# A change to a kernel

A Trainium2 kernel in raw Bass. Each change is traced through the code before it is run; then its result is given, and at the end why.

## The inputs

From the reference program:

~~~python
D_MODEL = 1024
BATCH = 1
SEQ = 256
DEPTH = 2
GRID_W = 64
CTX_LEN = 256
N_MIXERS = 2
N_HEADS = 16
N_KV_HEADS = 4
HEAD_DIM = D_MODEL // N_HEADS
GROUP = N_HEADS // N_KV_HEADS
Q_DIM = N_HEADS * HEAD_DIM
KV_DIM = N_KV_HEADS * HEAD_DIM
WINDOW = 128
BLOCK = 128
ROPE_THETA = 10000.0
ROPE_QUARTER = HEAD_DIM // 4
CONV_WIDTH = 3
D_FF = 2816
N_MOD = 9
RMS_EPS = 1e-6
NEG_INF = -1e30
HALF_STEP = 0.5
DEPTH_2 = 1
HEAD_DIM_2 = 64
ROPE_DIM = HEAD_DIM_2 // 4
ROPE_THETA_2 = 500000.0
NORM_EPS = 1e-6
ATTN_SCALE = HEAD_DIM_2 ** -0.5
NSA_HEADS = 8
NSA_GROUPS = 2
NSA_REP = NSA_HEADS // NSA_GROUPS
CMP_LEN = 32
CMP_STRIDE = 16
CMP_HIDDEN = 256
SEL_BLOCK = 64
SEL_TOPN = 8
WINDOW_2 = 512
WIN_QBLOCK = 128
NSA_QCHUNK = 64
MOBA_HEADS = 8
MOBA_BLOCK = 256
MOBA_TOPK = 3
MOBA_QCHUNK = 16
PAD_MULT = 256
D_FF_2 = ((-(-8 * D_MODEL // 3)) + 255) // 256 * 256
PLE_DIM = 256
IN_COLS = sum(IN_SPLITS)
IN_CUTS = tuple(int(c) for c in np.cumsum(IN_SPLITS)[:-1])
def setup_inputs(seed=0):
    out = dict(first_inputs(seed))
    for name, value in second_inputs(seed + 1).items():
        if name != "x":
            out[name + "_2"] = value
    return out
def setup_inputs(seed=0):
    import zlib
    import numpy as np
    out = dict(_drawn_inputs(seed))
    spreads = {}
    factors = {'attn_sink': 8.0,
     'nsa_q_gain_2': 7.18,
     'nsa_kc_gain_2': 8.0,
     'nsa_ks_gain_2': 8.0,
     'nsa_kw_gain_2': 8.0,
     'nsa_pe_k_2': 8.0,
     'nsa_pe_v_2': 3.951,
     'moba_q_gain_2': 7.178,
     'moba_k_gain_2': 8.0,
     'g_ple_2': 3.98}
    for name, (base, spread) in spreads.items():
        noise = np.random.default_rng([zlib.crc32(name.encode()), seed]).standard_normal(out[name].shape)
        drawn = base * np.exp(spread * noise) if base else spread * noise
        out[name] = __import__('jax').numpy.asarray(drawn.astype(out[name].dtype))
    for name, factor in factors.items():
        out[name] = (out[name] * factor).astype(out[name].dtype)
    return out
~~~

## The kernel

This version passes the check below. Parts that the changes do not touch are left out, as marked.

~~~python
from collections import namedtuple
from contextlib import ExitStack
import concourse.bass as bass
from concourse import mybir
F32 = mybir.dt.float32
F32R = mybir.dt.float32r
I32 = mybir.dt.int32
ALU = mybir.AluOpType
ACT = mybir.ActivationFunctionType
P = 128
D = 1024
NC = D // P
S = 256
# ... lines 14 to 16 left out
HID = max(FFN_HALVES)
assert sum(FFN_HALVES) * P == D_FF
N_MOD = 9
HD = 64
# ... lines 21 to 31 left out
X, Z = 0, 1
# ... lines 33 to 36 left out
def weight_units():
    units, first = [], {}
    def phase(name, ul, elems, src=None, at=0, cols=COLS[X]):
        first[name] = len(units)
# ... lines 41 to 81 left out
UNITS, FIRST = weight_units()
COUNT = {name: sum(u.phase == name for u in UNITS) for name in FIRST}
def phase_units(*names):
    return [u for name in names for u in range(FIRST[name], FIRST[name] + COUNT[name])]
# ... lines 86 to 108 left out
def build(nc, t, out, vec_at):
    pe, dve, act, sp, pool = nc.tensor, nc.vector, nc.scalar, nc.sync, nc.gpsimd
    mem = ExitStack()
    def sb(name, shape, dt=F32, stack=None):
        return (stack or mem).enter_context(nc.sbuf_tensor(name, list(shape), dt))
    def sem(name):
        return nc.alloc_semaphore(name)
# ... lines 116 to 119 left out
    ident, ones, head_ones, swap1 = (mats[:, j, :] for j in range(4))
# ... lines 121 to 126 left out
    sq = sb("sq", [P, 2, T2])
    ssum = sb("ssum", [P, 2, T2])
    tok = sb("tok", [P, 9])
    stats = sb("stats", [P, 5, 64])
# ... lines 131 to 137 stand in the diff
    ring = [gate_tmp[:, 0, :], gate_tmp[:, 1, :], prod[:, 0, :], prod[:, 1, :]]
    pair_slots = [gate_tmp, prod]
    b1 = ExitStack()
    h1 = [sb(f"h{j}", [P, NC, T2], F32R, b1) for j in range(2)]
# ... lines 142 to 150 stand in the diff
    kv_raw = sb("kv_raw", [P, 8 * S], F32, apart)
    sb("skip1", [P, NC, T2], F32, apart)
    q_raw = sb("q_raw", [P, NC, S], F32, apart)
    apart.close()
    hid1 = [sb(f"hid{j}", [P, HID, T2], F32R, b1) for j in range(2)]
# ... lines 156 to 182 left out
    dump = ps_s[:, 2:4, :].rearrange("p a n -> p (a n)")
# ... lines 184 to 212 left out
    def vec(name, j=0, n=1):
        a = vec_at[name] + j
        return vecs[:, a:a + n]
# ... lines 216 to 244 left out
    BESIDE = {
# ... lines 246 to 300 left out
    att1 = attention_plan(items1, hid1, 0, 0, [ps_g[:, 0:2, :]],
                          [gate_tmp[:], sq[:], q_flat[:, 0], q_flat[:, 1]],
                          [ps_s[:, 2:4, :], ps_g[:, 2:4, :]], [prod[:], ssum[:]])
    att2 = attention_plan(items2, hid2, len(items1) // 2, NC, [ps_g[:, 0:2, :]],
                          [t_[:, :, n:n + S] for n in (0, S) for t_ in (gate_tmp, sq)],
# ... lines 306 to 313 left out
    consts_in = sem("consts_in")
    x_in, ctx_in = sem("x_in"), sem("ctx_in")
    band_in, rope1_in = sem("band_in"), sem("rope1_in")
    p_there = sem("p_there")
# ... lines 318 to 334 stand in the diff
    ab_made = sem("ab_made")
    n_mult, n_shift, n_high, n_low, o_scaled, o_mult, o_added = (
        [sem(f"{n}_{s}") for s in "xz"]
        for n in ("n_mult", "n_shift", "n_high", "n_low", "o_scaled", "o_mult", "o_added"))
# ... lines 339 to 344 left out
        sem(n) for n in ("i_scores", "i_top", "i_max", "i_exp", "i_total", "i_sum", "i_normed", "i_turned", "i_copied",
                         "i_out", "i_half", "i_kept", "i_sink"))
    gn_hi, gn_lo = sem("gn_hi"), sem("gn_lo")
    roots_kept, gates_made, rooted, shift_kept, prod_made = (
        sem(n) for n in ("roots_kept", "gates_made", "rooted", "shift_kept", "prod_made"))
# ... lines 350 to 353 left out
        sem(n) for n in ("br_logits", "br_rooted", "br_sig", "br_turned", "br_copied", "br_made"))
    r_square, r_summed, r_var, r_std, r_rows, r_spread, r_normed = (
        sem(n) for n in ("r_square", "r_summed", "r_var", "r_std", "r_rows", "r_spread", "r_normed"))
    r_swapped, r_cos, r_sin, r_rotated = (sem(n) for n in ("r_swapped", "r_cos", "r_sin", "r_rotated"))
    c_first, c_hidden, c_turned, c_hid_c, c_second = (
        sem(n) for n in ("c_first", "c_hidden", "c_turned", "c_hid_c", "c_second"))
    kc_copied, vc_copied, kc_squared, kc_summed, kc_var, kc_std, kc_step, kc_swapped, kc_made = (
        sem(n) for n in ("kc_copied", "vc_copied", "kc_squared", "kc_summed", "kc_var", "kc_std", "kc_step",
                         "kc_swapped", "kc_made"))
    merge_a, merge_sum, merge_hi, merge_lo = (sem(n) for n in ("merge_a", "merge_sum", "merge_hi", "merge_lo"))
    p_hi, p_lo = sem("p_hi"), sem("p_lo")
    pair_mult, pair_added = sem("pair_mult"), sem("pair_added")
# ... lines 366 to 388 stand in the diff
            for g in MOD_OF.get(u - 3, ()):
                if g >= N_FIRST + 2:
                    sp.wait_ge(mod_step, 2 * (g - N_FIRST - 1))
                sp.dma_start(mod_raw[g % 2][:], t["w_mod"][g]).then_inc(mod_in[g % 2], 16)
        for pair in range(NC // 2):
            two = slice(2 * pair, 2 * pair + 2)
            sp.wait_ge(pair_added, pair + 1)
            sp.dma_start(out[:, two, :], x[:, two, 0:S]).then_inc(stored, 16)
        sp.wait_ge(stored, 16 * (NC // 2))
# ... lines 398 to 413 stand in the diff
        def sums(r, s):
            if r == 0:
                pe.wait_ge(consts_in, 48)
            pe.wait_ge(sq_added[s], added_ahead(r + 1, s))
            summed = [pair_of(ssum, s)[:, a, :] for a in range(2)]
# ... lines 419 to 421 left out
            for j in range(2):
                for n, part in enumerate(summed):
                    mm = pe.matmul(ps_s[:, s, S + j:S + j + 1], part[:, j * P:(j + 1) * P],
                                   ones[:, 0:1], start=(n == 0), stop=(n == len(summed) - 1))
            mm.then_inc(sums_done[s], 1)
        def spread_out(r, s):
            pe.wait_ge(rstd_made[s], r + 1)
            for j in range(2):
                mm = pe.matmul(ps_s[:, s, j * P:(j + 1) * P],
                               tok[:, 4 * s + 2 + j:4 * s + 3 + j].to_broadcast([P, P]), ident, start=True, stop=True)
            mm.then_inc(spread[s], 1)
# ... lines 433 to 437 left out
        def feature_unit(u, acts, kc, mt, ready=None, beside=None, one_bank=False):
            w = [w_[u % 2][:, 0:kc * mt * P].rearrange("p (k n) -> p k n", k=kc) for w_ in (w_hi, w_lo)]
            cs = SHIFTED if UNITS[u].phase[:3] == "gu3" else UNITS[u].cols
            for half in range(2):
# ... lines 442 to 444 left out
                for m in range(mt):
                    for k in range(half * kc // 2, (half + 1) * kc // 2):
# ... lines 447 to 450 left out
                        for n, (wp, ap) in enumerate(PARTS):
                            at = own_bank(u)[:, m, :] if one_bank else ps_g[:, 2 * (u % 2) + m, cs]
                            mm = pe.matmul(at, w[wp][:, k, m * P:(m + 1) * P], acts[ap][:, k, cs],
                                           start=(k == 0 and n == 0 and not (one_bank and m)),
                                           stop=(k == kc - 1 and n == 2 and (m == mt - 1 or not one_bank)))
                mm.then_inc(half_done if half == 0 else unit_done, 1)
        def token_unit(u, acts, beside=None):
# ... lines 458 to 460 left out
            for i in range(UNITS[u].cols.start // P, UNITS[u].cols.stop // P):
                for k in range(NC):
                    if beside is not None:
                        beside(i * NC + k)
                    for n, (wp, ap) in enumerate(PARTS):
                        mm = pe.matmul(ps_g[:, 2 * (u % 2) + i // 2, S * (i % 2):S * (i % 2) + S],
                                       acts[ap][:, k, i * P:(i + 1) * P], w[wp][:, k, :],
                                       start=(k == 0 and n == 0), stop=(k == NC - 1 and n == 2))
                    if k == NC // 2 - 1 and (i + 1) * P == UNITS[u].cols.stop:
                        mm.then_inc(half_done, 1)
            mm.then_inc(unit_done, 1)
        def feature_phase(name, acts, kc, mt, ready=None, beside=None):
            for n, u in enumerate(phase_units(name)):
                feature_unit(u, acts, kc, mt, ready if n == 0 else None,
                             None if beside is None else lambda at, n=n: beside(n, at))
        def root_at(i, sums_i, spread_i):
            def beside(n, at):
                if (n, at) == sums_i:
                    sums(sum_in(i), X)
                if (n, at) == spread_i:
                    spread_out(sum_in(i), X)
            return beside
        def norms_at(s, o, sums_o, spread_o, i, sums_i, spread_i):
            def beside(n, at):
                if (n, at) == sums_o:
                    sums(sum_out(o), s)
                if (n, at) == spread_o:
                    spread_out(sum_out(o), s)
                if (n, at) == sums_i:
                    sums(sum_in(i), s)
                if (n, at) == spread_i:
                    spread_out(sum_in(i), s)
# ... lines 493 to 518 left out
        def conv():
# ... lines 520 to 523 left out
            feature_phase("conv_outx", hid1, NC, 2, lambda k: pe.wait_ge(half_lo, b + k // 2 + 1))
# ... lines 525 to 531 left out
        def attention(a):
# ... lines 533 to 540 left out
            def turn_probs(t_):
# ... lines 542 to 544 left out
                for h in range(2):
                    it = a.items[2 * t_ + h]
                    pe.wait_ge(i_normed, 2 * (a.b + t_) + h + 1)
                    for k in range(-(-it.n // P)):
                        w = min(P, it.n - k * P)
                        mm = pe.transpose(a.turned[t_ % banks][0:w, h, k * P:(k + 1) * P],
                                          a.scores[t_ % len(a.scores)][:, h, k * P:k * P + w], ident)
                mm.then_inc(i_turned, 1)
            def outputs(t_):
# ... lines 554 to 559 left out
                for k in range(last):
                    for h in range(2):
                        it = a.items[2 * t_ + h]
                        mm = pe.matmul(ps_s[it.half * HD:(it.half + 1) * HD, a.closed[2 * t_] % 2,
# ... lines 564 to 566 left out
                mm.then_inc(i_out, 1)
# ... lines 568 to 599 left out
        def branch_matmuls():
            pe.wait_ge(gn_lo, 1)
            for k in range(NC):
                for n, (wp, ap) in enumerate(PARTS):
                    mm = pe.matmul(ps_s[0:24, 2, 0:S], gn[wp][:, k * 24:(k + 1) * 24], h2[ap][:, k, :],
                                   start=(k == 0 and n == 0), stop=(k == NC - 1 and n == 2))
            mm.then_inc(br_logits, 1)
        def branch_turn():
            pe.wait_ge(br_sig, 1)
            for qt in range(2):
                mm = pe.transpose(ps_s[:, 3, qt * 24:(qt + 1) * 24], gate_t[:, qt * P:(qt + 1) * P], ident[0:24, 0:24])
            mm.then_inc(br_turned, 1)
        def sum_rows(pairs):
            for pair in pairs:
                pe.wait_ge(r_square, pair + 1)
                for j in (2 * pair, 2 * pair + 1):
                    g = 32 * (j % 4)
                    mm = pe.matmul(ps_s[g:g + 32, 0, 0:S], to_row[:, j // 4, :],
                                   ring[pair % 4][:, S * (j % 2):S * (j % 2) + S],
                                   start=(j < 4), stop=(j + 4 >= NT))
            mm.then_inc(r_summed, 1)
        def compress(kv):
# ... lines 622 to 625 left out
            for jp in range(16):
                g = 32 * (jp % 4)
                mm = pe.matmul(ps_s[g:g + 32, 1, 0:S], flat[:, kv, jp, :], compress_w(kv, jp),
                               start=(jp < 4), stop=(jp >= 12))
            mm.then_inc(c_first, 1)
        BANKS = (2, 3, 0)
        def spread_rows(pairs, normed_before):
# ... lines 633 to 635 left out
            for n, pair in enumerate(pairs):
                for j in (2 * pair, 2 * pair + 1):
                    mm = pe.matmul(ps_s[:, BANKS[n], S * (j % 2):S * (j % 2) + S], from_row[:, j, :], rows[:],
                                   start=True, stop=True)
                mm.then_inc(r_spread, 1)
# ... lines 641 to 647 left out
        def turn_hidden():
            pe.wait_ge(c_hidden, 2)
            for kv in range(2):
                for m in range(2):
                    a = 30 * (2 * kv + m)
                    mm = pe.matmul(ps_s[:, 1, a:a + 30], hid_t[:, kv, m * P:(m + 1) * P], vec("add_groups", 0, 30),
                                   start=True, stop=True)
            mm.then_inc(c_turned, 1)
        def compress_second():
# ... lines 657 to 661 left out
            for g in range(2):
                for m in range(2):
                    mm = pe.matmul(ps_s[0:15, 1, S + g * HD:S + (g + 1) * HD], hid_c[:, 1, m, g * 15:g * 15 + 15],
                                   vec("cw2_v", m * HD, HD), start=(m == 0), stop=(m == 1))
            mm.then_inc(c_second, 1)
# ... lines 667 to 714 left out
        def up_phase():
            for u in phase_units("w_up"):
                w = [w_[u % 2][:].rearrange("p (k n) -> p k n", k=NC) for w_ in (w_hi, w_lo)]
                for src in range(2):
# ... lines 719 to 723 left out
                    for m in range(2):
                        for k in range(4):
                            for n, (wp, ap) in enumerate(PARTS):
                                mm = pe.matmul(ps_g[:, 2 * (u % 2) + m, src * S:(src + 1) * S],
                                               w[wp][:, 4 * src + k, m * P:(m + 1) * P], hid2[ap][:, 4 * src + k, :],
                                               start=(k == 0 and n == 0), stop=(k == 3 and n == 2))
                    mm.then_inc(half_done if src == 0 else unit_done, 1)
        def ple():
# ... lines 732 to 735 left out
            for pair in range(NC // 2):
                for m in (2 * pair, 2 * pair + 1):
                    for k in range(2):
                        for n, (wp, ap) in enumerate(PARTS):
                            mm = pe.matmul(proj[pair][:, S * (m % 2):S * (m % 2) + S], w[wp][:, k, m * P:(m + 1) * P],
                                           p_r[ap][:, k, :], start=(k == 0 and n == 0), stop=(k == 1 and n == 2))
                if pair == 2:
                    mm.then_inc(half_done, 1)
            mm.then_inc(unit_done, 1)
            root = root_at(8, (0, 2), (0, 14))
            for u in phase_units("ple_gate"):
                feature_unit(u, h2, NC, 2, normed(8, X) if UNITS[u].ul == 0 else None,
                             lambda at, n=UNITS[u].ul: root(n, at), one_bank=True)
        sums(sum_in(0), X)
        first_mods()
        ffn(0, 0, h1, hid1)
        conv()
        ffn(1, 2, h1, hid1)
        ffn(2, 3, h1, hid1)
        attn_layer()
        rstd(sum_out(4), X)
        ffn(3, 5, h1, hid1)
# ... lines 758 to 760 left out
        feature_phase("w_out", h2, NC, 2, lambda k: pe.wait_ge(merge_lo, k // 2 + 1))
        ffn(4, 7, h3, hid2)
        ple()
    def vector_program():
# ... lines 765 to 794 stand in the diff
                cols = slice(n * half, (n + 1) * half)
                dve.wait_ge(hi_made, 2 * u + n + 1)
                dve.tensor_tensor(w_lo[u % 2][:, cols], w_raw[u % 2][:, cols], w_hi[u % 2][:, cols].bitcast(F32),
                                  ALU.subtract).then_inc(lo_made, 1)
        def low_split(u):
            low_half(u, 0)
            low_half(u, 1)
        def low_ahead(u):
            low_half(u + 3, 0)
        def low_put_off(u):
            if grows(u + 2):
                low_ahead(u - 1)
            low_half(u + 2, 1)
            low_ahead(u)
        def mod_products(g):
# ... lines 810 to 812 left out
            if n:
                dve.wait_ge(mod_step, 2 * n - 1)
            product(w, g, X, dump).then_inc(mod_step, 1)
            product(w, g, Z, w).then_inc(mod_step, 1)
        def root(r, s):
            var, rstd = tok[:, 4 * s:4 * s + 2], tok[:, 4 * s + 2:4 * s + 4]
            dve.wait_ge(sums_done[s], r + 1)
            dve.tensor_scalar(var, ps_s[:, s, S:S + 2], 1.0 / D, EPS, ALU.mult, ALU.add).then_inc(var_made[s], 1)
# ... lines 821 to 824 left out
        def mods_there(layer, k):
            needed = 2 * ((layer * N_MOD + k + 1) * NC - N_FIRST)
            if needed > 0:
                dve.wait_ge(mod_step, needed)
        def root_out(o, s):
# ... lines 830 to 834 left out
            if o == 4:
# ... lines 836 to 839 left out
                dve.tensor_tensor(h1[1][:, :, shift_cols], mod_at(layer, k)[:, :, 0:1].to_broadcast([P, NC, 2]),
                                  h1[0][:, :, shift_cols].bitcast(F32), ALU.subtract).then_inc(shift_lo, 1)
# ... lines 842 to 846 left out
        def scale_in(i):
# ... lines 848 to 870 left out
        def in_mult(i, s, p):
            if p == 0:
                dve.wait_ge(spread[s], sum_in(i) + 1)
            if p >= 2:
                dve.wait_ge(n_low[s], 4 * i + p - 1)
            dve.tensor_tensor(slot(p, s), x[:, 2 * p:2 * p + 2, COLS[s]], spread_of(s),
                              ALU.mult).then_inc(n_mult[s], 1)
        def in_low(i, s, h, p):
            two = slice(2 * p, 2 * p + 2)
            dve.wait_ge(n_high[s], 4 * i + p + 1)
            dve.tensor_tensor(h[1][:, two, COLS[s]], slot(p, s), h[0][:, two, COLS[s]].bitcast(F32),
                              ALU.subtract).then_inc(n_low[s], 1)
# ... lines 883 to 900 left out
        def beside(code, o, i, s, h):
            if "v" in code:
                root_out(o, s)
            out_pairs(o, s, [int(c) for c in code if c.isdigit()])
            if "V" in code:
                root_in(i, s)
            for p in range(4):
                if "abcd"[p] in code:
                    in_pair(i, s, h, p)
# ... lines 910 to 914 left out
        def turn_of(u, hid=None, keep_off=False):
# ... lines 916 to 919 left out
            if ph[:3] in ("gu3", "gu4"):
# ... lines 921 to 923 left out
                if ph[2] == "3":
                    dve.tensor_copy(stats[:, j, 0:2], ps_g[:, 2 * j:2 * j + 2, S]).then_inc(shift_kept, 1)
                    dve.wait_ge(shift_kept, ROOTED[u] + 1)
                dve.tensor_tensor(gate_tmp[:, j, cs], ps_g[:, 2 * j, cs], roots, ALU.mult).then_inc(rooted, 1)
                dve.tensor_tensor(prod[:, j, cs], ps_g[:, 2 * j + 1, cs], roots, ALU.mult).then_inc(evac, 1)
# ... lines 929 to 952 left out
            elif ph == "dn4a" or ph[:2] == "dn" and ph[3] == "b":
# ... lines 954 to 957 left out
                dve.tensor_tensor(d, d, ps_g[:, 2 * j, cs], ALU.add).then_inc(evac, 1)
            elif ph == "w_out":
                d = x[:, 2 * ul:2 * ul + 2, 0:S]
                dve.wait_ge(unit_done, u + 1)
                dve.tensor_tensor(d, d, ps_g[:, 2 * j:2 * j + 2, 0:S], ALU.add).then_inc(evac, 1)
# ... lines 963 to 1001 left out
        def window(us, codes, o, i, s, hid=None):
            beside(codes[0], o, i, s, h1)
            for u, code in zip(us, codes[1:], strict=True):
                turn_of(u, hid)
                beside(code, o, i, s, h1)
                low_ahead(u)
# ... lines 1008 to 1075 left out
        def attn_layer():
# ... lines 1077 to 1095 left out
            dve.tensor_scalar(vec("neg_sink", 0, 16), vec("sink", 0, 16), -1.0, None, ALU.mult).then_inc(neg_made, 1)
# ... lines 1097 to 1133 left out
        BANKS = (2, 3, 0)
# ... lines 1135 to 1155 left out
        def projections():
# ... lines 1157 to 1203 left out
            dve.scalar_tensor_tensor(kc, kc, vec("kc_gain"), kc_tmp, ALU.mult, ALU.mult).then_inc(kc_step, 1)
# ... lines 1205 to 1246 left out
        def ple():
# ... lines 1248 to 1251 left out
            for u in phase_units("ple_gate"):
                ul = UNITS[u].ul
                two = slice(2 * ul, 2 * ul + 2)
# ... lines 1255 to 1261 left out
                low_half(u + 2, 1)
                low_ahead(u)
        def split_p():
            dve.wait_ge(p_hi, 1)
            dve.tensor_tensor(p_r[1][:], p_in, p_r[0][:].bitcast(F32), ALU.subtract).then_inc(p_lo, 1)
        def last_of(name):
            return phase_units(name)[-1]
# ... lines 1269 to 1291 stand in the diff
        window(phase_units("conv_cux"), BESIDE["cux"], 0, 1, Z)
        turns(phase_units("conv_cuz"))
        dve.wait_ge(conv_step, 2 * len(CONV))
        turns(phase_units("conv_b"), hid1)
        turns(phase_units("conv_outx"))
        window(phase_units("conv_outz"), BESIDE["outz"], 1, 2, X)
        window(phase_units("gu1ax"), BESIDE["gux"], 1, 2, Z, hid1)
        ffn_units(1, hid1)
        window(phase_units("dn1bz"), BESIDE["dnz"], 2, 3, X)
        window(phase_units("gu2ax"), BESIDE["gux"], 2, 3, Z, hid1)
        ffn_units(2, hid1)
        window(phase_units("dn2bz"), BESIDE["dnz"], 3, 4, X)
# ... lines 1304 to 1313 left out
        ffn_units(3, hid1, last_off=True)
# ... lines 1315 to 1332 left out
    def scalar_program():
        def high_half(u, n):
            if u < len(UNITS):
                half = UNITS[u].elems // 2
                cols = slice(n * half, (n + 1) * half)
                if n == 0:
                    act.wait_ge(raw_in[u % 2], 16 * (u // 2 + 1))
                if u >= 2:
                    act.wait_ge(half_done if n == 0 and not grows(u) else unit_done, u - 1)
                act.activation(w_hi[u % 2][:, cols], w_raw[u % 2][:, cols], ACT.Copy).then_inc(hi_made, 1)
        def high_split(u):
            high_half(u, 0)
            high_half(u, 1)
        def high_ahead(u):
            high_half(u + 3, 0)
        def high_put_off(u):
            if grows(u + 2):
                high_ahead(u - 1)
            high_half(u + 2, 1)
            high_ahead(u)
        def squares(r, s, p, src):
            if p == 0 and r:
                act.wait_ge(sums_done[s], r)
            into = pair_of(ssum if p == 0 else sq, s)
            if p == 3 and r in LAST_APART[s] and r % 2 == 0:
                into = last_squares(r, s)
            elif p >= 2:
                act.wait_ge(sq_added[s], added_ahead(r, s) + p - 1)
# ... lines 1361 to 1381 stand in the diff
            act.activation(var, var, ACT.Sqrt).then_inc(std_made[s], 1)
        def sqrt_ready():
            act.activation(tok[:, 8:9], tok[:, 8:9], ACT.Sqrt)
        def scaled(o, s, p):
            if p >= 2:
                act.wait_ge(o_added[s], 4 * o + p - 1)
            for a in range(2):
                ins = act.activation(slot(p, s)[:, a, :], y[:, 2 * p + a, COLS[s]], ACT.Copy,
# ... lines 1390 to 1401 left out
            squares(sum_out(o) + 1, s, p, x)
            if p < 2:
                scaled(o, s, p + 2)
# ... lines 1405 to 1411 stand in the diff
                for a in range(2):
                    c = 2 * p + a
                    ins = act.activation(slot(p, s)[:, a, :], slot(p, s)[:, a, :], ACT.Identity,
                                         bias=mod_at(layer, k)[:, c, s:s + 1], scale=ab[:, 0, c, s:s + 1])
                ins.then_inc(n_shift[s], 1)
                act.wait_ge(n_shift[s], 4 * i + p + 1)
            act.activation(h[0][:, 2 * p:2 * p + 2, COLS[s]], slot(p, s), ACT.Copy).then_inc(n_high[s], 1)
        def unrooted_high(i, p):
            for c in (2 * p, 2 * p + 1):
                ins = act.activation(UNROOTED[i][0][:, c, 0:S], x[:, c, 0:S], ACT.Copy, scale=unrooted_scale(i, c))
            ins.then_inc(n_high[X], 1)
        def pairs_beside(code, o, i, s, h):
# ... lines 1424 to 1428 left out
            for p in range(4):
                if "abcd"[p] in code:
# ... lines 1431 to 1436 left out
        def beside(code, o, i, s, h):
            root_beside(code, o, i, s, False)
            pairs_beside(code, o, i, s, h)
# ... lines 1440 to 1445 left out
        def back_and_in(o, i):
            sqrt_ready()
            if i == 5:
                layer, k, n = IN[5]
                act.activation(h1[0][:, :, shift_cols], mod_at(layer, k)[:, :, 0:1].to_broadcast([P, NC, 2]),
                               ACT.Copy).then_inc(shift_hi, 1)
# ... lines 1452 to 1465 left out
        def turn_of(u, hid=None, keep_off=False):
# ... lines 1467 to 1474 left out
            elif ph[:3] == "gu4":
                act.wait_ge(rooted, ROOTED[u] + 1)
                act.activation(gate_tmp[:, j, cs], gate_tmp[:, j, cs], ACT.Silu).then_inc(gate_made, 1)
            elif ph[:2] == "gu" or ph[:7] == "conv_cu":
# ... lines 1479 to 1481 left out
                act.activation(gate_tmp[:, j, cs], ps_g[:, 2 * j, cs],
                               ACT.Silu if ph[:2] == "gu" else ACT.Copy).then_inc(gate_made, 1)
            elif ph[:2] == "dn" and ph[3] == "a" and ph != "dn4a":
                act.wait_ge(unit_done, u + 1)
                act.activation(y[:, ul, cs], ps_g[:, 2 * j, cs], ACT.Copy).then_inc(evac, 1)
            elif ph[:8] == "conv_out" or ph == "attn_o":
                act.wait_ge(unit_done, u + 1)
                act.activation(y[:, 2 * ul:2 * ul + 2, cs], ps_g[:, 2 * j:2 * j + 2, cs],
                               ACT.Copy).then_inc(evac, 1)
            elif ph[:7] == "attn_kv":
                act.wait_ge(unit_done, u + 1)
                if ul == 0:
                    act.activation(k_raw[:, :, cs], ps_g[:, 2 * j:2 * j + 2, cs], ACT.Copy).then_inc(evac, 1)
                else:
                    act.activation(v_tok1[:, 2 * s:2 * s + 2, :], ps_g[:, 2 * j + s, :].rearrange("p (a n) -> p a n", a=2),
                                   ACT.Copy).then_inc(evac, 1)
# ... lines 1498 to 1501 left out
            elif ph == "attn_q":
                act.wait_ge(unit_done, u + 1)
                act.activation(q_raw[:, 2 * ul:2 * ul + 2, :], ps_g[:, 2 * j:2 * j + 2, 0:S],
                               ACT.Copy).then_inc(evac, 1)
# ... lines 1506 to 1524 left out
            if ph[:2] == "gu":
# ... lines 1526 to 1529 left out
                act.activation(hid[0][:, ul, cs], prod[:, j, cs], ACT.Copy).then_inc(half_hi, 1)
            elif ph[:7] == "conv_cu":
                act.wait_ge(evac, u + 1)
                act.activation(y[:, ul, cs], wide[:, j, s, 1:S + 1], ACT.Copy,
                               scale=vec("conv_w", NC + ul)).then_inc(conv_mid, 1)
            elif ph == "conv_b":
                act.wait_ge(evac, u + 1)
                act.activation(hid[0][:, 2 * ul:2 * ul + 2, :], prod[:], ACT.Copy).then_inc(half_hi, 1)
# ... lines 1538 to 1550 left out
        def window(us, codes, o, i, s, hid=None):
            if "v" in codes[0] + codes[1]:
                sqrt_ready()
            beside(codes[0], o, i, s, h1)
            for u, code in zip(us, codes[1:], strict=True):
                turn_of(u, hid)
                root_beside(code, o, i, s, True)
                pairs_beside(code, o, i, s, h1)
                high_ahead(u)
        def attention(a, behind=None):
# ... lines 1561 to 1573 left out
            def copy_turned(t_):
# ... lines 1575 to 1579 left out
                act.activation(a.probs[t_ % 2][0:w, :, 0:m], a.turned[t_ % len(a.turned)][0:w, :, 0:m],
                               ACT.Copy).then_inc(i_copied, 1)
            def keep_high(t_):
                it = a.items[2 * t_ + 1]
                if it.close:
                    act.wait_ge(i_out, a.b + t_ + 1)
                    act.activation(a.hid[0][:, it.tile, 0:S], ps_s[:, a.closed[2 * t_ + 1] % 2, 0:S],
                                   ACT.Copy).then_inc(i_half, 1)
# ... lines 1588 to 1596 left out
        def attn_layer():
            act.wait_ge(mod_step, 2 * mods_by(FIRST["attn_kvx"]))
# ... lines 1599 to 1636 left out
        def projections():
# ... lines 1638 to 1648 left out
            act.activation(gn[0], gate_n[:], ACT.Copy).then_inc(gn_hi, 1)
# ... lines 1650 to 1665 left out
            act.activation(branch, ps_s[:, 3, 0:48].rearrange("p (q n) -> p q n", q=2),
                           ACT.Copy).then_inc(br_copied, 1)
# ... lines 1668 to 1678 left out
            act.activation(hid_t[:, 0, :], ps_s[:, 1, 0:S], ACT.Copy).then_inc(c_hidden, 1)
# ... lines 1680 to 1682 left out
            act.activation(hid_t[:, 1, :], ps_s[:, 1, 0:S], ACT.Copy).then_inc(c_hidden, 1)
# ... lines 1684 to 1686 left out
            act.activation(hid_c[:].rearrange("p k m n -> p (k m n)"), ps_s[:, 1, 0:120],
                           ACT.Silu).then_inc(c_hid_c, 1)
            turn_of(c[1])
            act.wait_ge(c_second, 1)
            act.activation(kc, ps_s[:, 1, KC], ACT.Copy).then_inc(kc_copied, 1)
            act.activation(v_cmp, ps_s[0:15, 1, S:S + 2 * HD], ACT.Copy).then_inc(vc_copied, 1)
# ... lines 1693 to 1699 left out
        def beside_gates(step_):
            for n, u in enumerate(D_UNITS):
                if 0 < n < len(D_UNITS) - 1:
                    if step_ == step_by(n, 2 * NC):
                        turn_of(u)
                    if step_ == step_by(n + 1, NC):
                        high_ahead(u)
        def sigmoids(ul):
            for tiles in (slice(2 * ul, 2 * ul + 2), slice(NC + 2 * ul, NC + 2 * ul + 2)):
                ins = act.activation(gates[:, tiles, :], gates[:, tiles, :], ACT.Sigmoid)
            ins.then_inc(gates_made, 1)
        def up_phase():
            for u in phase_units("w_up"):
                ul = UNITS[u].ul
                high_half(u + 2, 1)
# ... lines 1715 to 1717 left out
                act.activation(h2[0][:, 2 * ul:2 * ul + 2, :], merged, ACT.Copy).then_inc(merge_hi, 1)
                high_ahead(u)
        def last_of(name):
            return phase_units(name)[-1]
        def ffn_units(f, hid, last_off=False):
# ... lines 1723 to 1734 stand in the diff
        window(phase_units("conv_cux"), BESIDE["cux"], 0, 1, Z)
        turns(phase_units("conv_cuz"))
        turns(phase_units("conv_b"), hid1)
        turns(phase_units("conv_outx"))
        window(phase_units("conv_outz"), BESIDE["outz"], 1, 2, X)
        window(phase_units("gu1ax"), BESIDE["gux"], 1, 2, Z, hid1)
        ffn_units(1, hid1)
        window(phase_units("dn1bz"), BESIDE["dnz"], 2, 3, X)
        window(phase_units("gu2ax"), BESIDE["gux"], 2, 3, Z, hid1)
        ffn_units(2, hid1)
        window(phase_units("dn2bz"), BESIDE["dnz"], 3, 4, X)
# ... lines 1746 to 1749 left out
        ffn_units(3, hid1, last_off=True)
# ... lines 1751 to 1764 left out
        act.activation(p_r[0][:], p_in, ACT.Copy).then_inc(p_hi, 1)
# ... lines 1766 to 1769 left out
    def pool_program():
        def add(r, s, p):
# ... lines 1772 to 1776 left out
            pool.tensor_tensor(ssum[:, s, :], ssum[:, s, :], sq[:, s, :], ALU.add).then_inc(sq_added[s], 1)
# ... lines 1778 to 1780 left out
        def window(codes, o, s, per_pair):
            for n, code in enumerate(codes):
                if per_pair and n and n % per_pair == 0:
                    add(sum_out(o), Z, n // per_pair - 1)
                for c in code:
                    if c.isdigit():
                        add(sum_out(o) + 1, s, int(c))
# ... lines 1788 to 1813 left out
def _units(w, kc, cols):
    import numpy as np
    K, N = w.shape
    assert K == kc * P and N % cols == 0
    return np.ascontiguousarray(w.reshape(kc, P, N // cols, cols).transpose(2, 1, 0, 3)
                                .reshape(N // cols, P, kc * cols))
# ... lines 1820 to 1827 left out
def layout(i):
# ... lines 1829 to 1869 left out
    t["mats"] = np.ascontiguousarray(np.stack([eye, np.ones((P, P), f32), head_ones, swap1], axis=1))
    to_row, from_row = np.zeros((P, 4, 32), f32), np.zeros((P, 14, P), f32)
    for j in range(14):
        for half in range(2):
            n = slice(half * HD, (half + 1) * HD)
# ... lines 1875 to 1881 left out
    ang = np.repeat(ang[:, :, None, :], 2, axis=2).reshape(S, HD)
    t["rope1"] = np.ascontiguousarray(np.stack([np.tile(np.cos(ang).T, (2, 1)), np.tile(np.sin(ang).T, (2, 1))], axis=1)).astype(f32)
    band = np.zeros((P, 2, T2), f32)
    for qt in range(2):
        off = np.abs(np.arange(S)[None, :] - (qt * P + np.arange(P))[:, None])
        band[:, qt, 0:S] = np.where(off <= 128, 0.0, NEG)
    t["band"] = band
# ... lines 1889 to 1896 stand in the diff
        for j in range(2):
            gu, dn = i["ffn_w_gu"][l, j], i["ffn_w_down"][l, j]
            t[f"gu{l}{j}"] = _units(_paired(gu[:, :D_FF], gu[:, D_FF:]), NC, 2 * P)
            t[f"dn{l}{j}a"] = _units(dn[:n0 * P], n0, P)
            t[f"dn{l}{j}b"] = _units(dn[n0 * P:], n1, P)
    cw = i["conv_w_in"][0]
    t["conv_cu"] = _units(_paired(cw[:, D:2 * D], cw[:, 2 * D:]), NC, 2 * P)
    t["conv_b"] = _units(cw[:, :D], NC, 2 * P)
    t["conv_out"] = _units(i["conv_w_out"][0], NC, 2 * P)
    wq = i["attn_w_qkv"][0]
    heads = [(tile // 4) * 8 + half * 4 + tile % 4 for tile in range(8) for half in range(2)]
    t["attn_q"] = _units(wq[:, :D].reshape(D, 16, HD)[:, heads].reshape(D, D), NC, 2 * P)
    t["attn_kv"] = _units(wq[:, D:], NC, 2 * P)
    t["attn_o"] = _units(i["attn_w_o"][0].reshape(16, HD, D)[heads].reshape(D, D), NC, 2 * P)
    tri = np.where(np.arange(P)[None, :] <= np.arange(P)[:, None], 0.0, NEG)
    blocks = [np.where(16 * np.arange(15)[None, :] + 31 <= (qt * P + np.arange(P))[:, None], 0.0, NEG) for qt in range(2)]
    t["causal"] = np.concatenate([np.zeros((P, P)), tri] + blocks, axis=1).astype(f32)
    t["positions"] = np.ascontiguousarray(i["positions_2"][0])
# ... lines 1915 to 1948 left out
~~~

## The check

Each version is built for the chip and then run in the instruction-level simulator with its race detector on. The run must end, and the outputs must be finite and agree with the reference within bounds. A version can fail by a data race, a semaphore race, a deadlock, NaN or inf, wrong values, a read of memory that it has not written, or a refusal by the build. The simulator fills memory that was never written with NaN and refuses most reads of bytes that still belong to an earlier tile. The race detector takes semaphore waits and drains, with what follows from them, as order. Queue order serves between TensorE's matmuls and transposes, except in the row-tile case below; on another engine it does not order a compute instruction's write after an earlier compute instruction's read, whatever the distance. It also counts as data races, when nothing orders them, two engines on one PSUM bank and 32-partition quadrant, reads included; two matmuls from different row tiles of one tiling mode into one bank and quadrant; and two Pool instructions in which different Q7 cores both read or both write the same 16 partitions, the cores being counted from each operand's start partition. A wait on an engine's compute instruction covers its earlier compute instructions. Most reads of SBUF or PSUM bytes last written under another tensor's name are refused, padding included.

## Change 1, to the kernel above

~~~diff
--- before.py
+++ after.py
@@ -131,7 +131,7 @@
     y = sb("y", [P, NC, T2])
     mod_raw = [sb(f"mod_raw{j}", [P, D]) for j in range(2)]
     mod_sb = sb("mod_sb", [P, N_MODS, 2])
-    cond = sb("cond", [P, NC, 2])
+    cond = sb("cond", [P, NC, 32])
     ab = sb("ab", [P, 2, NC, 2])
     ps_g = mem.enter_context(nc.psum_tensor("ps_g", [P, 4, 512], F32))
     ps_s = mem.enter_context(nc.psum_tensor("ps_s", [P, 4, 512], F32))
@@ -142,9 +142,8 @@
     wide = sb("wide", [P, 2, 2, S + 2], F32, b1)
     cond_b = sb("cond_b", [P, 2, D], F32, b1)
     early1 = ExitStack()
-    w_scale = [y[:].rearrange("p a (b n) -> p (a b) n", n=P).rearrange("p (m k) n -> p m k n", m=4),
-               sb("w_scale", [P, 4, NC, P], F32, early1)[:]]
-    w_shift = sb("w_shift", [P, NC, D], F32, early1)
+    w_first = [y[:].rearrange("p a (b n) -> p (a b) n", n=P).rearrange("p (m k) n -> p m k n", m=4)]
+    w_first += [sb(f"w_first{n}", [P, 4, NC, P], F32, early1)[:] for n in range(1, 4)]
     early1.close()
     apart = ExitStack()
     sb("skip0", [P, NC, T2], F32, apart)
@@ -318,17 +317,18 @@
     tables_in, cw1_in = sem("tables_in"), sem("cw1_in")
     stored = sem("stored")
     cond_in = sem("cond_in")
-    scale_in = [sem(f"scale_in{j}") for j in range(2)]
-    shift_in = [sem(f"shift_in{j}") for j in range(NC)]
+    first_in = [sem(f"first_in{j}") for j in range(4)]
     raw_in = [sem(f"raw_in{j}") for j in range(2)]
     mod_in = [sem(f"mod_in{j}") for j in range(2)]
     hi_made, lo_made = sem("hi_made"), sem("lo_made")
     half_done, unit_done, evac = sem("half_done"), sem("unit_done"), sem("evac")
     gate_made, half_hi, half_lo = sem("gate_made"), sem("half_hi"), sem("half_lo")
     cond_made = sem("cond_made")
-    mod_step, first_mod = sem("mod_step"), [sem(f"first_mod_{s}") for s in "xz"]
+    mod_step, cond_cleared = sem("mod_step"), sem("cond_cleared")
     by_pe, copied_by_pe, first_turned = sem("by_pe"), sem("copied_by_pe"), sem("first_turned")
     first_kept = sem("first_kept")
+    first_rows = [ssum[:, Z, :], sq[:, Z, :]]
+    first_tiles = [slice(NC, NC + 4), slice(NC + 4, 2 * NC), slice(0, 4), slice(4, NC)]
     sq_made, sq_added, sums_done, var_made, std_made, rstd_made, spread = (
         [sem(f"{n}_{s}") for s in "xz"]
         for n in ("sq_made", "sq_added", "sums_done", "var_made", "std_made", "rstd_made", "spread"))
@@ -366,23 +366,19 @@
     def sync_program():
         for dst, src in ((vecs[:], t["vecs"]), (mats[:], t["mats"]), (swap2[:], t["swap2"])):
             sp.dma_start(dst, src).then_inc(consts_in, 16)
-        sp.dma_start(cond_b[:], t["cond"].partition_broadcast(P)).then_inc(cond_in, 16)
-        def shifts(a, b):
-            for g in range(a, b):
-                sp.dma_start(w_shift[:, g, :], t["w_mod"][g]).then_inc(shift_in[g], 16)
         def weights(u):
             unit = UNITS[u]
             if u >= 2:
                 sp.wait_ge(lo_made, 2 * (u - 2) + 2)
             sp.dma_start(w_raw[u % 2][:, 0:unit.elems], t[unit.src][unit.at]).then_inc(raw_in[u % 2], 16)
         sp.dma_start(x[:, :, 0:S], t["x"]).then_inc(x_in, 16)
-        sp.dma_start(w_scale[0], t["w_scale"][0]).then_inc(scale_in[0], 16)
-        shifts(0, 4)
-        sp.dma_start(w_scale[1], t["w_scale"][1]).then_inc(scale_in[1], 16)
+        for n in range(4):
+            sp.dma_start(w_first[n], t["w_first"][n]).then_inc(first_in[n], 16)
         weights(0)
-        shifts(4, NC)
         sp.dma_start(x[:, :, S:T2], t["ctx"]).then_inc(ctx_in, 16)
-        for u in range(1, len(UNITS)):
+        weights(1)
+        sp.dma_start(cond_b[:], t["cond"].partition_broadcast(P)).then_inc(cond_in, 16)
+        for u in range(2, len(UNITS)):
             weights(u)
             if u - 3 in MOD_OF and UNITS[u - 3].phase == "gu3b":
                 sp.wait_ge(i_kept, NC)
@@ -398,16 +394,17 @@
     def tensor_program():
         def first_mods():
             pe.wait_ge(cond_made, 1)
-            for n in range(2):
-                pe.wait_ge(scale_in[n], 16)
+            for n in range(4):
+                pe.wait_ge(first_in[n], 16)
                 for k in range(NC):
-                    mm = pe.matmul(ps_g[0:2, n, :], cond[:, k, :], w_scale[n][:, :, k, :],
-                                   start=(k == 0), stop=(k == NC - 1))
+                    g = 32 * (k % 4)
+                    mm = pe.matmul(ps_g[g:g + 32, n % 2, :], cond[:, k, :], w_first[n][:, :, k, :],
+                                   start=(k < 4), stop=(k >= 4))
                 mm.then_inc(by_pe, 1)
                 pe.wait_ge(copied_by_pe, n + 1)
                 for m in range(4):
-                    mm = pe.transpose(ps_g[:, 2 + n, 2 * m:2 * m + 2], ring[n][0:2, m * P:(m + 1) * P],
-                                      ident[0:2, 0:2])
+                    mm = pe.matmul(ps_g[:, 2, 8 * n + 2 * m:8 * n + 2 * m + 2], first_rows[n % 2][:, m * P:(m + 1) * P],
+                                   vec("add_groups", 0, 2), start=True, stop=True)
                 mm.then_inc(first_turned, 1)
                 if n == 0:
                     spread_out(sum_in(0), X)
@@ -765,30 +762,31 @@
         def product(w, g, s, into):
             return dve.tensor_tensor_reduce(into, w, cond_b[:, s, :], 1.0, b_mod[:, g, s:s + 1],
                                             ALU.mult, ALU.add, mod_sb[:, g, s:s + 1])
-        def first_products(tiles, s):
-            for g in tiles:
-                if s == X:
-                    dve.wait_ge(shift_in[g], 16)
-                    if g:
-                        dve.wait_ge(first_mod[X], g)
-                product(w_shift[:, g, :], g, s, dump if s == X else w_shift[:, g, :]).then_inc(first_mod[s], 1)
-        def first_scales(n):
-            tiles = slice(NC + 4 * n, NC + 4 * n + 4)
+        def first_part(n):
+            tiles = first_tiles[n]
             dve.wait_ge(first_turned, n + 1)
-            dve.tensor_tensor(mod_sb[:, tiles, :], ps_g[:, 2 + n, 0:8].rearrange("p (m s) -> p m s", s=2),
+            dve.tensor_tensor(mod_sb[:, tiles, :], ps_g[:, 2, 8 * n:8 * n + 8].rearrange("p (m s) -> p m s", s=2),
                               b_mod[:, tiles, :], ALU.add).then_inc(first_kept, 1)
-        def first_mods():
+        def first_norm():
             dve.memset(tok[:, 8:9], 1.0).then_inc(first_kept, 1)
             dve.wait_ge(consts_in, 48)
             root(sum_in(0), X)
-            dve.wait_ge(cond_made, 2)
-            first_products(range(4), X)
-            first_scales(0)
-            low_split(0)
-            first_products(range(4, NC), X)
-            first_scales(1)
+            first_part(0)
+            first_part(1)
             dve.wait_ge(first_kept, 3)
             first_scale_of_norm()
+            in_mult(0, X, 0)
+            in_mult(0, X, 1)
+            first_part(2)
+            first_part(3)
+            low_half(0, 0)
+            in_low(0, X, h1, 0)
+            in_mult(0, X, 2)
+            in_low(0, X, h1, 1)
+            low_half(0, 1)
+            in_mult(0, X, 3)
+            in_low(0, X, h1, 2)
+            in_low(0, X, h1, 3)
         def low_half(u, n):
             if u < len(UNITS):
                 half = UNITS[u].elems // 2
@@ -1269,23 +1267,15 @@
         def ffn_units(f, hid, last_off=False):
             turns(phase_units(*[n for n in (f"gu{f}az", f"gu{f}a", f"dn{f}a", f"gu{f}b", f"dn{f}bx", f"dn{f}b")
                                 if n in FIRST]), hid, last_off)
+        dve.memset(cond[:], 0.0).then_inc(cond_cleared, 1)
         dve.memset(wide[:, :, :, 0:1], 0.0).then_inc(pads_made, 1)
         dve.memset(wide[:, :, :, S + 1:S + 2], 0.0).then_inc(pads_made, 1)
         dve.wait_ge(x_in, 16)
-        first_mods()
-        beside("abcd", None, 0, X, h1)
+        first_norm()
         low_split(1)
         low_half(2, 0)
-        dve.wait_ge(ctx_in, 16)
-        first_products((2, 3), Z)
-        dve.wait_ge(first_mod[Z], 2)
-        for n, u in enumerate(phase_units("gu0ax")):
-            turn_of(u, hid1)
-            beside(BESIDE["first"][n + 1], None, 0, Z, h1)
-            if n < 3:
-                first_products(((4, 5), (6, 7), (0, 1))[n], Z)
-                dve.wait_ge(first_mod[Z], 2 * n + 4)
-            low_ahead(u)
+        window(phase_units("gu0ax"), BESIDE["first"], None, 0, Z, hid1)
+        dve.wait_ge(cond_made, 2)
         ffn_units(0, hid1)
         window(phase_units("dn0bz"), BESIDE["dnz"], 0, 1, X)
         dve.wait_ge(pads_made, 2)
@@ -1361,21 +1351,25 @@
             act.activation(into, src[:, 2 * p:2 * p + 2, COLS[s]], ACT.Square).then_inc(sq_made[s], 1)
         def first_mods():
             act.wait_ge(consts_in, 48)
-            act.activation(cond[:], vec("cond", 0, 2 * NC).rearrange("p (k s) -> p k s", s=2),
+            act.wait_ge(cond_cleared, 1)
+            act.activation(cond[:, :, 0:2], vec("cond", 0, 2 * NC).rearrange("p (k s) -> p k s", s=2),
                            ACT.Silu).then_inc(cond_made, 1)
-            act.wait_ge(cond_in, 16)
-            act.activation(cond_b[:], cond_b[:], ACT.Silu).then_inc(cond_made, 1)
             act.wait_ge(x_in, 16)
             for p in range(4):
                 squares(sum_in(0), X, p, x)
             act.wait_ge(first_kept, 1)
             sqrt_ready()
             root(sum_in(0), X)
-            for n in range(2):
+            for n in range(4):
                 act.wait_ge(by_pe, n + 1)
-                act.activation(ring[n][0:2, :], ps_g[0:2, n, :], ACT.Copy).then_inc(copied_by_pe, 1)
-                if n == 0:
-                    high_split(0)
+                if n >= 2:
+                    act.wait_ge(first_turned, n - 1)
+                act.activation(first_rows[n % 2], ps_g[:, n % 2, :], ACT.Copy).then_inc(copied_by_pe, 1)
+            high_half(0, 0)
+            for p in range(4):
+                if p == 2:
+                    high_half(0, 1)
+                taken_in(0, X, h1, p)
         def root(r, s):
             var = tok[:, 4 * s:4 * s + 2]
             act.wait_ge(var_made[s], r + 1)
@@ -1405,7 +1399,7 @@
         def taken_in(i, s, h, p):
             act.wait_ge(n_mult[s], 4 * i + p + 1)
             if i == 0:
-                act.wait_ge(first_mod[s], NC)
+                act.wait_ge(first_kept, 5)
             if i < 6:
                 layer, k, n = IN[i]
                 act.wait_ge(ab_made, 2 * i + 1)
@@ -1723,12 +1717,13 @@
             turns(phase_units(*[n for n in (f"gu{f}az", f"gu{f}a", f"dn{f}a", f"gu{f}b", f"dn{f}bx", f"dn{f}b")
                                 if n in FIRST]), hid, last_off)
         first_mods()
-        beside("abcd", None, 0, X, h1)
         high_split(1)
         act.wait_ge(ctx_in, 16)
         for p in range(4):
             squares(sum_in(0), Z, p, x)
         high_half(2, 0)
+        act.wait_ge(cond_in, 16)
+        act.activation(cond_b[:], cond_b[:], ACT.Silu).then_inc(cond_made, 1)
         window(phase_units("gu0ax"), BESIDE["first"], None, 0, Z, hid1)
         ffn_units(0, hid1)
         window(phase_units("dn0bz"), BESIDE["dnz"], 0, 1, X)
@@ -1889,8 +1884,9 @@
     t["x"] = np.ascontiguousarray(_fmajor(i["x"][0]))
     t["ctx"] = np.ascontiguousarray(_fmajor(i["ctx"][0]))
     t["cond"] = np.ascontiguousarray(np.stack([i["c"][0], i["c_ctx"]]))
-    t["w_scale"] = np.ascontiguousarray(
-        _units(i["w_mod"][0][:, D:2 * D], NC, P).reshape(2, 4, P, NC, P).transpose(0, 2, 1, 3, 4))
+    t["w_first"] = np.ascontiguousarray(np.concatenate(
+        [_units(i["w_mod"][0][:, n * D:(n + 1) * D], NC, P).reshape(2, 4, P, NC, P).transpose(0, 2, 1, 3, 4)
+         for n in (1, 0)]))
     t["w_mod"] = np.ascontiguousarray(np.concatenate([i["w_mod"][n].T for n in range(2)]).reshape(-1, P, D))
     n0, n1 = FFN_HALVES
     for l in range(2):
~~~

### Trace

1. The diff, hunk by hunk.
 - `cond` grows to [P, NC, 32].
 - `w_scale` and `w_shift` become four `w_first` tiles, with `w_first[0]` laid over `y`.
 - Semaphores: `first_in[0..3]` and `cond_cleared` appear; `scale_in`, `shift_in` and `first_mod` go. `first_rows` aliases `ssum[:, Z]` and `sq[:, Z]`; `first_tiles` lists four tile ranges.
 - SP: four first loads, `cond_b` loaded after `weights(1)`.
 - PE `first_mods`: four parts, M=32 matmuls into `ps_g` bank n%2 in four column groups, then four small matmuls into bank 2, columns 8n..8n+7.
 - DVE: `first_part(n)` reads bank 2; `first_norm` interleaves `in_mult`, `in_low` and `low_half`; `cond` is cleared; the Z products go.
 - ACT: copies of whole banks to `first_rows`, then the splits and `taken_in`; `taken_in` waits on `first_kept` 5; the Silu of `cond_b` moves later.
 - Host: `w_first` holds scale (1) and then shift (0).

2. Space. `w_scale` was 4·8·128·4 = 16384 bytes per partition and `w_shift` 8·1024·4 = 32768. The three new tiles are 3·16384 = 49152, the same sum. `cond` grows from 64 to 1024 bytes. Growth is 960 bytes, which is small.

3. Are the zero columns of `cond` written before PE reads them? DVE clears all of `cond` and increments `cond_cleared`; ACT waits on it and writes columns 0:2, incrementing `cond_made`; PE waits `cond_made` 1. The chain covers both writers.

4. Values. For n=0, k=0..7 gives g = 0, 32, 64, 96, 0, 32, 64, 96. `start=(k < 4)` opens each quadrant of the bank once and k=4..7 adds to it. The Trainium skill's page on PSUM says the start clears a bank by the quadrants written, so the four groups do not disturb each other. All 128 partitions are written, 30 of each 32 with zeros. The copy moves [P, 512], and the product with `vec("add_groups", 0, 2)` folds the four groups. The contents of `add_groups` are left out; its 30-column use in `turn_hidden` on the same 32-row grouping is consistent with picking row c of each group. The matmuls contract over all 128 rows, so no two row tiles meet. Tile order: `w_first` 0,1 are scale, stored at NC.. ; 2,3 are shift, stored at 0..NC. That agrees with `first_tiles`.

5. Reuse of banks 0 and 1. PE part 2 writes bank 0 after `pe.wait_ge(copied_by_pe, 2)` in part 1, while ACT's read of bank 0 was increment 1. Part 3 writes bank 1 after `copied_by_pe` 3, beyond ACT's read of it at increment 2. Closed.

6. Reuse of `first_rows`. ACT at n=2 overwrites `ssum[:, Z]` after `first_turned` 1, which PE raises when the part-0 readers finish; at n=3, `first_turned` 2 frees `sq[:, Z]`. Afterwards ACT's Z squares write `ssum` again: is PE's read in part 2 over? ACT passed `taken_in` with `first_kept` 5, which needs `first_part(3)` and therefore `first_turned` 4. Ordered.

7. Is bank 2 safe across parts? Previously the turned values went to `ps_g[:, 2 + n, ...]`, one bank per part. Now every part uses `ps_g[:, 2, 8 * n + 2 * m:...]`. DVE reads part 0 with `dve.wait_ge(first_turned, n + 1)`, n=0, from `ps_g[:, 2, 0:8]`, on all partitions. What must PE pass before its part-1 matmuls into bank 2, columns 8..15?
 - `spread_out(sum_in(0), X)`: waits `rstd_made[X]` 1. That comes from DVE's `root`, which is issued before `first_part(0)`, so it covers nothing of that read.
 - `first_in[1]` 16: a load.
 - `copied_by_pe` 2: ACT's copy at n=1, which waits only `by_pe` 2 after its own earlier work.
 
 None of these follows `first_part(0)`; its increment, `first_kept`, is not waited on by PE here.

8. Could ACT bring in the order indirectly? Before its second copy ACT waits `first_kept` 1. DVE's first increment of it is the memset of `tok`, ahead of `root`, so value 1 is met without `first_part(0)`. At n=2 ACT waits `first_turned` 1, a PE increment. `first_kept` 5 is waited for in `taken_in`, after all four copies. No path exists.

9. Concretely: after `first_turned` reaches 1, DVE may read bank 2 columns 0:8 at any time after `root`, while PE proceeds through eight part-1 matmuls and writes bank 2. Columns differ, but the skill's PSUM page says that disjoint columns of one bank and quadrant still collide, and the check counts a bank and quadrant shared by two engines as a data race. The same holds for `first_part(1)` against part 2 and `first_part(2)` against part 3. `first_part(1)` waiting `first_turned` 2 orders it after part 1's write only.

10. Can the waits deadlock? DVE: `in_mult` 0, 1, parts 2, 3 bring `first_kept` to 5. ACT: `high_half(0, 0)`, `taken_in` 0, 1, `high_half(0, 1)`. DVE: `low_half(0, 0)` meets `hi_made` 1, `in_low` 0 meets `n_high` 1, `in_mult` 2 meets `n_low` 1, then `in_low` 1, `low_half(0, 1)` at `hi_made` 2, `in_mult` 3 at `n_low` 2. ACT's `taken_in` 2 needs `n_mult` 3, which by then exists. It runs through.

11. `cond_b` is activated after `cond_in` 16, and DVE waits `cond_made` 2 after the first window. Whether a deferred product falls inside that window rests on `MOD_OF`, which is left out.

12. Weighing. Space, counts and progress hold in the printed lines. The bank 2 overlap has no ordering path on any schedule, so the race detector is expected to report PE's write against DVE's read of `ps_g` bank 2 at the start of the kernel. The forecast is a data race.

Verdict before the run: it fails with a data race (chance of passing: 6 in 100).

### Result

The version failed with a data race.

~~~text
PsumBankConflict: PSUM bank conflict (core 0): PE WRITE(ps_g) and the earlier DVE READ(ps_g) both use PSUM bank 2, partitions 0-31, and nothing orders them: the earlier instruction is DVE instruction #7 and engine PE is only synchronized with DVE instructions through #6.
Prior Instruction I-16618 : DVE TensorTensor wait:S[first_turned]>=1 out=[dt.float32@mod_sb_set+16:[[288, 128], [1, 8]]] in=[dt.float32@ps_g_set+1024:[[2048, 128], [1, 8]], dt.float32@vecs_set+32:[[911, 128], [1, 8]]] op=AluOpType.add  update:S[first_kept]++1
Current Instruction I-985 :  PE Matmult wait:S[copied_by_pe]>=2 out=[dt.float32@ps_g_set+1032:[[2048, 128], [1, 2]]] in=[dt.float32@vecs_set+881:[[911, 128], [1, 2]], dt.float32@sq_set+512:[[1024, 128], [1, 128]]] start_tensor_calc=True stop_tensor_calc=True tile_size=(128, 128) tile_position=(0, 0) 
~~~

## Trying a fix

Steps 7 to 9 found it. The PE write at `ps_g_set+1032` is part 1, the DVE read at `ps_g_set+1024` is `first_part(0)`, DVE instruction #7. PE must wait for each part's `first_kept` before writing bank 2 again, in parts 1, 2 and 3.

~~~diff
--- before.py
+++ after.py
@@ -403,4 +403,6 @@
                 mm.then_inc(by_pe, 1)
                 pe.wait_ge(copied_by_pe, n + 1)
+                if n:
+                    pe.wait_ge(first_kept, n + 1)
                 for m in range(4):
                     mm = pe.matmul(ps_g[:, 2, 8 * n + 2 * m:8 * n + 2 * m + 2], first_rows[n % 2][:, m * P:(m + 1) * P],
~~~

The memset raises `first_kept` to 1 and `first_part(n - 1)` to n + 1, so each wait covers the last read of bank 2. The next increment needs `first_turned` n + 1, which follows the wait, so nothing overcounts. `spread_out` precedes part 1, so `in_mult` can run and no cycle appears. The remaining risk is a second fault in left-out lines, such as `MOD_OF` or `add_groups`. Chance of passing: 84 in 100.

The patched version passed the check.

The run confirms that PE's wait on `first_kept` closes the reported pair and that the waits make progress in the simulator; the patched version was not run on a chip. The patch cures the fault. It gives up the overlap of each part's turning matmuls with the previous part's DVE read. Alternating banks 2 and 3 in both `first_mods` and `first_part` would need waits only in parts 2 and 3.

## Why change 1 failed

The deciding rule comes from the check and from the Trainium skill's page on PSUM: two engines may not use one bank and quadrant unordered, even at disjoint columns. Before the change, `ps_g[:, 2 + n, ...]` gave each of its two parts a bank of its own. A chip would be harmed if the accesses overlap: that page gives `PSUM_COLLISION` with wrong reads. Overlap of this pair was not run.

The trace in hindsight. The forecast of a data race was right, and by the real cause. Steps 7 to 9 decided it, and they hold. The further pairs in step 9, part 2 against `first_part(1)` and part 3 against `first_part(2)`, are not in the message; the code leaves them unordered too. The patched version orders them by the same wait, at `first_kept` 3 and 4, though no run tested either alone. Step 4 rested on the left-out contents of `add_groups`, and step 11 on `MOD_OF`. The pass of the patched version settles both doubts for the check, as well as the progress argued in step 10; it shows nothing about a chip.

To carry over. When a change makes several PE parts share one PSUM bank and quadrant that another engine drains, check that each part's first write there is ordered after the drain of the part before it, by a wait or by what follows from one; separate columns are not enough.
